# A change to a kernel

A Trainium2 kernel in Tile. Each change is traced through the code before it is run; then its result is given, and at the end why.

## The inputs

From the reference program:

~~~python
D_MODEL = 1024
BATCH = 1
SEQ = 256
DEPTH = 2
GRID_W = 64
CTX_LEN = 256
MIX_WIDTH = D_MODEL
M_HEADS = 4
M_DV = MIX_WIDTH // (2 * M_HEADS)
M_DK = M_DV // 2
M_CHUNK = 128
A_HEADS = 8
A_KV_HEADS = 2
A_GROUP = A_HEADS // A_KV_HEADS
A_DH = (MIX_WIDTH - M_HEADS * M_DV) // A_HEADS
Q_BLOCK = 128
ROPE_THETA = 10000.0
D_FF = ((8 * D_MODEL // 3 + 127) // 128) * 128
N_EXPERTS = 8
TOP_K = 2
D_FF_EXPERT = 7 * D_MODEL // 2
EPS = 1e-6
SPLIT_SIZES = (M_HEADS * M_DK, M_HEADS * M_DK, M_HEADS * M_DV, M_HEADS * M_DV, 4 * M_HEADS,
               A_HEADS * A_DH, A_KV_HEADS * A_DH, A_KV_HEADS * A_DH)
D_IN = sum(SPLIT_SIZES)
kernel_name = 'hybrid_mlstm_gqa_moe_dit_prefix'
_drawn_inputs = setup_inputs
def setup_inputs(seed: int = 0) -> dict:
    key = jax.random.key(seed)
    ks = jax.random.split(key, 26)
    D = D_MODEL
    n_dense = (DEPTH + 1) // 2
    n_moe = DEPTH // 2
    def nrm(k, shape, scale):
        return jax.random.normal(k, shape, jnp.float32) * scale
    f_bias = jnp.linspace(3.0, 6.0, M_HEADS, dtype=jnp.float32)
    mlstm_gate_b = jnp.concatenate([
        nrm(ks[8], (DEPTH, M_HEADS), 0.1),
        f_bias + nrm(ks[9], (DEPTH, M_HEADS), 0.1),
        nrm(ks[10], (DEPTH, M_HEADS), 0.1),
        f_bias + nrm(ks[11], (DEPTH, M_HEADS), 0.1)], axis=-1)
    return {
        'x': nrm(ks[0], (BATCH, SEQ, D), 1.0),
        'c': nrm(ks[1], (BATCH, D), 1.0),
        'ctx': nrm(ks[2], (BATCH, CTX_LEN, D), 1.0),
        'c_ctx': nrm(ks[3], (D,), 1.0),
        'ada_w': nrm(ks[4], (DEPTH, D, 6 * D), 0.5 * D ** -0.5),
        'ada_b': nrm(ks[5], (DEPTH, 6 * D), 0.02),
        'norm1_w': 1.0 + nrm(ks[6], (DEPTH, D), 0.02),
        'norm2_w': 1.0 + nrm(ks[7], (DEPTH, D), 0.02),
        'w_in': nrm(ks[12], (DEPTH, D, D_IN), D ** -0.5),
        'mlstm_gate_b': mlstm_gate_b,
        'mlstm_norm_w': 1.0 + nrm(ks[13], (DEPTH, M_HEADS * M_DV), 0.02),
        'q_norm_w': 1.0 + nrm(ks[14], (DEPTH, A_DH), 0.02),
        'k_norm_w': 1.0 + nrm(ks[15], (DEPTH, A_DH), 0.02),
        'w_out': nrm(ks[16], (DEPTH, MIX_WIDTH, D), MIX_WIDTH ** -0.5),
        'ffn_w_gate': nrm(ks[17], (n_dense, D, D_FF), D ** -0.5),
        'ffn_w_up': nrm(ks[18], (n_dense, D, D_FF), D ** -0.5),
        'ffn_w_down': nrm(ks[19], (n_dense, D_FF, D), D_FF ** -0.5),
        'moe_router': nrm(ks[20], (n_moe, D, N_EXPERTS), D ** -0.5),
        'moe_w_gate': nrm(ks[21], (n_moe, N_EXPERTS, D, D_FF_EXPERT), D ** -0.5),
        'moe_w_up': nrm(ks[22], (n_moe, N_EXPERTS, D, D_FF_EXPERT), D ** -0.5),
        'moe_w_down': nrm(ks[23], (n_moe, N_EXPERTS, D_FF_EXPERT, D), D_FF_EXPERT ** -0.5),
        'final_norm_w': 1.0 + nrm(ks[24], (D,), 0.02),
    }
def setup_inputs(seed=0):
    import zlib
    import numpy as np
    out = dict(_drawn_inputs(seed))
    spreads = {}
    factors = {'norm1_w': 3.885,
     'norm2_w': 4.067,
     'mlstm_norm_w': 6.29,
     'q_norm_w': 8.0,
     'k_norm_w': 8.0,
     'final_norm_w': 2.856}
    for name, (base, spread) in spreads.items():
        noise = np.random.default_rng([zlib.crc32(name.encode()), seed]).standard_normal(out[name].shape)
        drawn = base * np.exp(spread * noise) if base else spread * noise
        out[name] = jnp.asarray(drawn.astype(out[name].dtype))
    for name, factor in factors.items():
        out[name] = (out[name] * factor).astype(out[name].dtype)
    return out
~~~

## The kernel

This version passes the check below. Parts that the changes do not touch are left out, as marked.

~~~python
import math
from contextlib import ExitStack
import numpy as np
import concourse.bass as bass
from concourse import mybir
from concourse._compat import with_exitstack
F32 = mybir.dt.float32
F32R = mybir.dt.float32r
BF = mybir.dt.bfloat16
I32 = mybir.dt.int32
AF = mybir.ActivationFunctionType
ALU = mybir.AluOpType
AX = mybir.AxisListType
PSUM = bass.MemoryType.PSUM
D = 1024
KT = 8
TOK = 512
CTX = 256
EPS = 1e-6
NFF = 22
FCUT = 24
FE = 3584
NE = 8
BIG = 1e30
NRAW = 2
NWH = 5
UB = 4
# ... lines 28 to 35 stand in the diff
NRW = (8, 8)
UNITS = ["g", "k0", "k1", "q0", "q1", "v0", "v1", "v2", "v3",
         "ak", "a0", "o0", "a1", "a2", "a3", "av", "o1", "o2", "o3"]
NU = len(UNITS)
HEAD = 3
ORDER = [0, 1, 4, 5, 2, 6, 7, 3]
TAIL = 3
TAILD = 3
C_ID = 0
C_COS = 128
C_SIN = 384
# ... lines 47 to 57 left out
def tile_hybrid(ctx: ExitStack, tc, a, tap=None):
    nc = tc.nc
    tap = tap or (lambda *_: None)
# ... lines 61 to 63 left out
    psum = [PS.enter_context(tc.tile_pool(name="psum", bufs=1, space=PSUM)), dict(mm=4, ax=4)]
    def ps(tag="ax", dt=F32, name=None):
        return psum[0].tile([128, 512], dt, tag=tag, name=name or f"ps_{tag}", bufs=psum[1][tag])
    def weave(*streams):
        live = [[t, i, g, dt] for i, (g, t, dt) in enumerate(streams)]
# ... lines 69 to 76 left out
    def run(g):
        for _ in g:
            pass
    def step(g, n=1):
        for _ in range(n):
# ... lines 82 to 88 left out
    PA = pa.enter_context(tc.tile_pool(name="pa", bufs=1, side="right", reuse_waits="tile"))
# ... lines 90 to 103 left out
    class Stream:
        def __init__(self, src):
            self.src, self.raw, self.w, self.ahead = src, [], [], 0
        def load(self, p):
            while len(self.raw) <= min(p, self.src.shape[0] - 1):
                t = PW.tile([128, 1024], F32, tag="raw", name="raw", bufs=NRAW)
                nc.sync.dma_start(t, self.src[len(self.raw)])
                self.raw.append(t)
        def ensure(self, p):
            while len(self.w) <= min(p, self.src.shape[0] - 1):
                self.load(len(self.w) + self.ahead)
# ... lines 115 to 117 left out
                act.activation(h, raw, AF.Copy)
                dve.tensor_sub(l, raw, h)
                self.w.append((h, l))
        def tile(self, i):
            self.ensure(i // 8 + 1)
            s = slice(i % 8 * 128, (i % 8 + 1) * 128)
            return [w[:, s] for w in self.w[i // 8]]
    stream = Stream(a["ws"])
    ident = sml[:, 158:286]
# ... lines 127 to 135 left out
    def late_consts():
# ... lines 137 to 139 left out
        dve.tensor_copy(identb, ident)
# ... lines 141 to 152 left out
    def ada(layer, part, pool, tag, n, bufs):
# ... lines 154 to 157 left out
        def load(k):
# ... lines 159 to 164 left out
        def products(o, k, row, first, last):
            for kt in range(KT):
                g = kt % 4
                t, z = w[k][kt * n // KT], kt % (KT // n) * 256
                pe.matmul(o[32 * g:32 * g + 32, 0:256], cz[:, kt, 16 - 2 * row:48 - 2 * row], t[:, z:z + 256],
                          start=(first and kt < 4), stop=(last and kt >= 4), tile_position=(0, 32 * g))
        def sums(o, ks):
            row = P1.tile([128, 256], F32, tag="u", name="adarow", bufs=UB)
            act.activation(row, o[:, 0:256], AF.Copy)
            o = ps("ax", name="adas")
            for i in range(2):
                pe.transpose(o[:, i * 128:(i + 1) * 128], row[:, i * 128:(i + 1) * 128], ident)
# ... lines 177 to 187 left out
        for i, (_, products, sums, k) in enumerate(todo):
            if k == 0:
                o = ps("ax", name="ada")
# ... lines 191 to 199 left out
    def square_add(acc, k, lo, hi=TOK):
        if k == 0:
            act.activation(acc[:, lo:hi], x[k][:, lo:hi], AF.Square)
        else:
            sq = PA.tile([128, TOK], F32, tag="sc", name="sq", bufs=4)
# ... lines 205 to 208 left out
    def rsqrt(pool, v, out, tag):
        n = v.shape[1]
        t = pool.tile([128, n], I32, tag=tag + "t", name="rst", bufs=2)
        y = pool.tile([128, n], F32, tag=tag + "y", name="rsy", bufs=2)
        u = t.bitcast(F32)
        dve.tensor_scalar(t, v.bitcast(I32), 1, None, op0=ALU.logical_shift_right)
        dve.tensor_scalar(y.bitcast(I32), t, -1.0, float(0x5F3759DF), op0=ALU.mult, op1=ALU.add)
        for i in range(3):
            dve.tensor_mul(u, y, y)
            dve.scalar_tensor_tensor(u, u, -0.5, v, op0=ALU.mult, op1=ALU.mult)
            dve.scalar_tensor_tensor(out if i == 2 else y, u, 1.5, y, op0=ALU.add, op1=ALU.mult)
    HALVES = ((0, 256, 1), (256, 512, 0))
    class Stats:
        def __init__(self, acc):
            self.acc, self.b = acc, None
# ... lines 224 to 227 left out
                self.b = ps("ax", name="rbc")
            s = ps("ax", name="ss")
# ... lines 230 to 235 left out
        def spread(self, lo, hi):
            t0, t1 = lo // 128, hi // 128
            for t in range(t0, t1):
                pe.matmul(self.b[:, t * 128:(t + 1) * 128], self.r[:, t - t0:t - t0 + 1].to_broadcast([128, 128]),
                          ident, start=True, stop=True)
# ... lines 241 to 253 left out
    def modulated(A, b, layer, which, halves, ks=range(KT)):
# ... lines 255 to 284 left out
                o[u] = ps("mm", name="mm")
# ... lines 286 to 293 left out
            o[u] = ps("mm", name="mm")
# ... lines 295 to 301 left out
                o[u] = ps("mm", name="mm")
# ... lines 303 to 308 left out
    def mixer(layer, pool, extra):
# ... lines 310 to 316 left out
        first = gemm(units(UNITS[:HEAD]), hp, lambda *z: evacs[0](*z), KT, head=HEAD, halves=not full)
        for _ in range(KT - 1 if full else 2 * KT - 1):
# ... lines 319 to 321 left out
        def tile(name, shape, tag=None, bufs=1, dt=F32):
            return M.tile(shape, dt, name=name, tag=tag or name, bufs=bufs)
        gt = tile("gt", [128, TOK])
# ... lines 325 to 350 left out
        def evac(key, o, *_):
# ... lines 352 to 364 left out
                    pt = ps("ax", name="vT")
# ... lines 366 to 371 left out
            elif key[0] == "a":
# ... lines 373 to 375 left out
                sq = PA.tile([128, TOK], F32, tag="sc", name="sq", bufs=4)
                act.activation(sq[:, lo:], o[:, lo:], AF.Square)
                def sums():
                    if not ssq:
                        ssq.append(ps("ax", name="ssq"))
                    if i == 4:
                        pe.matmul(ssq[0][0:32, :], cs[:, C_SEL - 128 + 32:C_SEL - 128 + 64], sq, start=True, stop=False,
                                  tile_position=(0, 0))
# ... lines 384 to 429 left out
            pt = ps("ax", name="gT")
# ... lines 431 to 453 left out
        def mlstm_head(h):
# ... lines 455 to 457 left out
            for d in range(2):
                r = 32 * d + h
                U = ps("ax", name="U")
# ... lines 461 to 469 left out
                for masked in (False, True):
# ... lines 471 to 475 left out
                    for s in range(4):
                        ts = [t for t in sees(d, s) if (t == s) == masked]
                        for t0, t1 in runs_of(ts):
                            oo = off[d, s, t0]
                            act.activation(Et[:, oo:oo + (t1 - t0) * 128], U[:, t0 * 128:t1 * 128], AF.Exp,
                                           scale=-1.0, bias=gc[:, s, d, h:h + 1])
                    yield
            for ss in ((0,), (1,), (2, 3)):
                p = ps("mm", name="S")
# ... lines 485 to 500 left out
                    op = ps("ax", name="O")
# ... lines 502 to 529 left out
            pt = ps("ax", name="hT")
# ... lines 531 to 545 left out
            pt = ps("ax", name="qkT")
# ... lines 547 to 557 left out
            pt = ps("ax", name="qkr")
# ... lines 559 to 568 left out
                b = ps("ax", name="qb")
# ... lines 570 to 574 left out
                rp = ps("ax", name="rp")
# ... lines 576 to 587 left out
        def attend(j):
            op = None
            segs = ([(0, 2)] if full else []) + [(2, 4)]
            for t0, ns in segs:
                PT = {}
                n = ns * 128
                for hv in range(2):
# ... lines 595 to 603 left out
                                sp[0] = ps("mm", name="sc")
                            s_ = sp[0][:, t * 256:(t + 1) * 256]
                        else:
                            s_ = ps("mm", name="sc")
# ... lines 608 to 614 left out
                    for t in range(2):
# ... lines 616 to 618 left out
                        q = ps("ax", name="pT")
                        for s in range(ns):
                            pe.transpose(q[:, s * 128:(s + 1) * 128], p[:, s * 128:(s + 1) * 128], ident)
                        src = q[:, :n].rearrange("p (s t) -> p s t", s=ns)
                        dst = pt[:, :, t * 128:(t + 1) * 128]
# ... lines 624 to 628 left out
                    op = ps("ax", name="av")
# ... lines 630 to 638 left out
        done = []
# ... lines 640 to 654 left out
        def projections(keys):
            yield from gemm(units(keys), hp, evac, KT)
            flush()
            done.append(True)
        def at():
            while not set(qa_keys) <= ready:
                yield
            yield from qk_norm()
            for j in range(4):
                yield from attend(j)
# ... lines 665 to 668 left out
        run(gg)
        run(qv)
        flush()
        rest = projections(UNITS[9:])
        weave(*zip((rest, ml(), at(), extra), *STEPS[layer]))
    def add_gated(layer, i, m, o, lo, hi):
        for c0, c1, j in HALVES:
            if lo <= c0 < hi:
                dve.scalar_tensor_tensor(x[m][:, c0:c1], o[:, c0:c1], mod(layer, i, j)[:, m:m + 1], x[m][:, c0:c1],
                                         op0=ALU.mult, op1=ALU.add)
# ... lines 679 to 683 left out
    def bridge(p, tail, acc, layer, which, g):
# ... lines 685 to 687 left out
        nxt = base[0] // 8
        step(p, tail)
        stream.ensure(nxt)
        step(p)
        S.sums(0, CTX)
        stream.ensure(nxt + 1)
# ... lines 694 to 696 left out
        run(p)
        stream.ensure(nxt + 2)
# ... lines 699 to 707 left out
    def ffn(acc):
        with tc.tile_pool(name="ff", bufs=1, reuse_waits="tile") as FF:
            f_rhs = [[], []]
            hold = {}
            def evac(key, o, *_):
                kind, m = key
                if kind == "g":
                    s = PA.tile([128, TOK], F32, tag="sc", name="sg", bufs=4)
# ... lines 716 to 722 left out
                act.activation(H, f, AF.Copy)
                dve.tensor_sub(L, f, H)
                f_rhs[m // 11].append((H, L))
            def evac_d(key, o, lo, hi):
                half, m = key
                add_gated(0, 5, m, o, lo, hi)
                if half == 1:
# ... lines 730 to 733 left out
            down = lambda i: [(0, (i, m)) for m in range(KT)]
            yield from gemm(gu[:FCUT], hp, evac, KT, head=HEAD, halves=True)
            yield from gemm(down(0), f_rhs[0], evac_d, 11)
            yield from gemm(gu[FCUT:], hp, evac, KT)
            yield from gemm(down(1), f_rhs[1], evac_d, 11, head=HEAD, tail=TAILD)
    a0, mx = ExitStack(), ExitStack()
    A0 = a0.enter_context(tc.tile_pool(name="a0", bufs=1))
    def mixer_pool(name, before=None):
# ... lines 742 to 748 left out
    load, products, sums = ada(0, 0, lambda: A0, "a0", 1, 6)
    load(0)
    stream.load(1)
    load(1)
    load(2)
    stream.load(2)
    for k in range(3, 6):
        load(k)
# ... lines 757 to 763 left out
    def products0(k):
        o = ps("ax", name="ada")
# ... lines 766 to 770 left out
    for k in range(KT):
# ... lines 772 to 774 left out
        if k + 6 < KT:
            load(k + 6)
        sums(row, [k])
        for j in range(2):
            dve.scalar_tensor_tensor(A[:, k, j:j + 1], mod(0, 1, j)[:, k:k + 1], 1.0, n1[:, 0, k:k + 1],
                                     op0=ALU.add, op1=ALU.mult)
# ... lines 781 to 786 left out
    run(g)
    mx.close()
    acc = [new_acc()]
    p = project(0, 0, acc)
    acc2 = []
    g = ffn(acc2)
    bridge(p, TAIL, acc, 0, 1, g)
    p, g = g, mixer(1, mixer_pool("mix1"), adas(lambda: mx.pool, (1, 1), (1, 2)))
    bridge(p, TAILD, acc2, 1, 0, g)
    run(g)
# ... lines 797 to 807 stand in the diff
                i = len(self.t) % sum(NRW)
# ... lines 809 to 815 stand in the diff
            self.issue(self.n)
            return self.t[self.n - n:self.n]
        def done(self, left):
# ... lines 819 to 827 stand in the diff
    wr0 = P1.tile([128, KT, NE], F32, name="wr0")
    nc.gpsimd.dma_start(wr0, a["router"])
    step(p, HEAD)
    g2 = RW.tile([128, D], F32, name="g2")
    g2c = mod(1, 5, 0)
    for c in range(2):
        o = ps("ax", name="g2p")
        for q in range(4):
            k = 4 * c + q
            pe.matmul(o[:, q * 128:(q + 1) * 128], g2c[:, k:k + 1].to_broadcast([128, 128]), ident,
                      start=True, stop=True)
        act.activation(g2[:, c * 512:(c + 1) * 512], o, AF.Copy)
    zb = RW.tile([128, 512], BF, name="zb")
    nc.gpsimd.memset(zb, 0.0)
    scale, shift = (RW.tile([128, KT], F32, name=n) for n in ("scale", "shift"))
    dve.scalar_tensor_tensor(scale, mod(1, 4, 0), 1.0, n2[:, 1, :], op0=ALU.add, op1=ALU.mult)
# ... lines 844 to 846 left out
    dve.tensor_mul(wr[:, :, 0:NE], wr0, scale.unsqueeze(2).to_broadcast([128, KT, NE]))
    o = ps("ax", name="lc")
    for k in range(KT):
        pe.matmul(o[:, 0:NE], shift[:, k:k + 1].to_broadcast([128, 128]), wr0[:, k, :], start=(k == 0), stop=(k == KT - 1))
    lc = RW.tile([128, NE], F32, name="lc")
    act.activation(lc, o[:, 0:NE], AF.Copy)
    def logits(ks):
        for k in ks:
            g = 32 * (k % 4)
            last = pe.matmul(lg[g:g + 32, 0:256], wr[:, k, :], x[k][:, 256:], start=(k < 4), stop=(k >= 4),
                             tile_position=(0, g))
        return last.ins
    step(p, KT - HEAD + 2)
    lg = ps("mm", name="lg")
    logits(range(4))
    run(p)
# ... lines 863 to 865 left out
    loader.issue(sum(NRW))
    RS = ctx.enter_context(tc.tile_pool(name="rs", bufs=1, reuse_waits="tile"))
    xt = RS.tile([128, 2, D], F32, name="xt")
    ht = RS.tile([128, 2, D], F32, name="ht")
    behind_lg = logits(range(4, KT))
    lgs = P1.tile([128, 256], F32, tag="u", name="lgs", bufs=UB)
    act.activation(lgs, lg[:, 0:256], AF.Copy)
    rms = RS.tile([128, 2], F32, name="rms")
    with tc.issue_after(behind_lg):
        o = ps("ax", name="ss")
# ... lines 876 to 878 left out
        dve.tensor_scalar(v[:, 0:2], o[:, 0:2], 1.0 / D, EPS, op0=ALU.mult, op1=ALU.add)
        rsqrt(P1, v[:, 0:2], rms, "n2")
        lg = ps("mm", name="lgT")
        for t in range(2):
            behind_lg = pe.transpose(lg[:, t * 128:(t + 1) * 128], lgs[:, t * 128:(t + 1) * 128], ident).ins
    def idle(n):
        o = ps("mm", name="idle")
        for _ in range(n):
            pe.matmul(o, zb[:, 0:128], zb, start=True, stop=True)
    with tc.issue_after(behind_lg):
        for t in range(2):
            for c in range(2):
                s = slice(c * 512, (c + 1) * 512)
                p = ps("ax", name="xT")
                for q in range(4):
                    pe_last = pe.transpose(p[:, q * 128:(q + 1) * 128], x[4 * c + q][:, 256 + t * 128:384 + t * 128], ident)
                behind_th = act.activation(ht[:, t, s], p, AF.Copy).ins
                last = pe_last.ins
        with tc.issue_after(last):
            idle(WARM[0])
    sm = lambda n, dt=F32: RS.tile([128, 2, NE], dt, name=n)
    col = lambda n: RS.tile([128, 2], F32, name=n)
    bc = lambda c: c.unsqueeze(2).to_broadcast([128, 2, NE])
    i8 = sml[:, 414:422].unsqueeze(1).to_broadcast([128, 2, NE])
    l0 = sm("l0")
    dve.tensor_reduce(l0, lg[:, 0:256].rearrange("p (t g r) -> p t r g", t=2, g=4)[:, :, 0:NE, :], axis=AX.X, op=ALU.add)
    dve.tensor_mul(l0, l0, bc(rms))
    dve.tensor_add(l0, l0, lc.unsqueeze(1).to_broadcast([128, 2, NE]))
    def pick(src, n):
        m, c = col(n + "m"), col(n + "i")
        o = sm(n + "o")
        dve.reduce_max(m, src, axis=AX.X)
        dve.tensor_tensor(o, src, bc(m), ALU.is_lt)
        dve.scalar_tensor_tensor(o, o, 16.0, i8, op0=ALU.mult, op1=ALU.add)
# ... lines 913 to 917 left out
    dve.scalar_tensor_tensor(l1, o1, -3.0e38, l0, op0=ALU.mult, op1=ALU.add)
# ... lines 919 to 922 left out
    rk = ps("mm", name="rk")
    pe.matmul(rk[:, 0:NE], ltri, selb[:, 0, :], start=True, stop=True)
    pe.matmul(rk[:, NE:2 * NE], ltri, selb[:, 1, :], start=True, stop=False)
    pe.matmul(rk[:, NE:2 * NE], onesb, selb[:, 0, :], start=False, stop=True)
    pe.matmul(rk[:, 2 * NE:3 * NE], onesb, selb[:, 0, :], start=True, stop=False)
    with tc.issue_after(pe.matmul(rk[:, 2 * NE:3 * NE], onesb, selb[:, 1, :], start=False, stop=True).ins):
        idle(WARM[1])
    cnt = RS.tile([128, NE], F32, name="cnt")
    third0 = RS.tile([128, 1], I32, name="third0")
    dve.tensor_copy(cnt, rk[:, 2 * NE:3 * NE])
    dve.tensor_scalar(third0, cnt[:, 0:1], 64.0, None, op0=ALU.is_gt)
    pos = sm("pos")
    dve.tensor_scalar(pos, sel, -4096.0, 4096.0, op0=ALU.mult, op1=ALU.add)
    dve.tensor_add(pos, pos, rk[:, 0:2 * NE].rearrange("p (t e) -> p t e", t=2))
# ... lines 937 to 943 stand in the diff
                                             op0=ALU.is_equal, op1=ALU.mult).ins
        g = XP.tile([128, KT, SLOTS], F32, tag="G", name="G", bufs=2)
        for n in range(2):
            p = ps("ax", name="ga")
            for q in range(4):
                k = 4 * n + q
                for t in range(2):
                    pe.matmul(p[:, q * SLOTS:(q + 1) * SLOTS], ht[:, t, k * 128:(k + 1) * 128], ohr[:, t, :],
                              start=(t == 0), stop=(t == 1))
            for q in range(4):
                k, z = 4 * n + q, p[:, q * SLOTS:(q + 1) * SLOTS]
                if q % 2:
                    dve.tensor_scalar(g[:, k, :], z, scale[:, k:k + 1], shift[:, k:k + 1], op0=ALU.mult, op1=ALU.add)
                else:
# ... lines 958 to 963 stand in the diff
        oht = ohts.pop(0)
        ohts.append(oht)
        dve.tensor_copy(oht[0:SLOTS], p[0:SLOTS, 0:256].rearrange("p (t c) -> p t c", t=2))
        return g, oht
    def scatter(y, oht, wcol):
        ye = XP.tile([128, D], F32, tag="ye", name="ye", bufs=1)
        for s in range(3):
            yc = XP.tile([128, 512], F32, tag="yc", name="yc", bufs=2)
            act.activation(yc[0:64, :], y[s][64:128, :], AF.Copy)
            for n in range(2):
                dve.tensor_add(ye[32 * s:32 * s + 32, n * 512:(n + 1) * 512], y[s][32 * n:32 * n + 32, :],
                               yc[32 * n:32 * n + 32, :])
        z = slice(0, SLOTS)
        dve.tensor_mul(ye[z], ye[z], g2[z])
        act.activation(yh[z], ye[z], AF.Copy)
        dve.tensor_sub(yl[z], ye[z], yh[z])
        def add():
            for n in range(2):
                s = slice(n * 512, (n + 1) * 512)
                for t in range(2):
                    p = ps("ax", name="scat")
                    pe.matmul(p, oht[:, t, :], yh[:, s], start=True, stop=False)
                    pe.matmul(p, oht[:, t, :], yl[:, s], start=False, stop=True)
# ... lines 987 to 996 stand in the diff
                    if first:
                        with c.Else():
                            zero(s)
                else:
                    behind[0] = body(s).ins
        def up(b, g, st, consume):
            w = load.take(KT)
            o = {s: ps("mm", name="up") for s in GROUPS}
            for k0, k1 in zip(UPS, UPS[1:]):
                def body(s):
                    for k in range(k0, k1):
                        for c in range(4):
                            last = pe.matmul(o[s][32 * c:32 * c + 32, 0:SC], g[:, k, 32 * s:32 * s + 32],
                                             w[k][:, c * SC:(c + 1) * SC], start=(k == 0), stop=(k == KT - 1),
                                             tile_position=(0, 32 * c))
                        if s == GROUPS[-1]:
                            load.done(KT - 1 - k)
                    return last
                def zero(s):
                    for c in range(4):
                        pe.matmul(o[s][32 * c:32 * c + 32, 0:SC], zb[:, 0:32], zb[:, 0:SC], start=True, stop=True,
                                  tile_position=(0, 32 * c))
                groups(b, body, zero, k0 == 0)
                if k1 == KT:
                    for s in GROUPS:
                        consume(s, o[s])
                yield
        def down(b, y, e):
            w = {}
            for i0, i1 in zip(DOWNS, DOWNS[1:]):
                for i, t in enumerate(load.take(i1 - i0)):
                    w[i0 + i] = t
                def body(s):
                    for i in range(i0, i1):
                        for par in range(2):
# ... lines 1032 to 1038 stand in the diff
                            load.done(i1 - 1 - i)
                    return last
                def zero(s):
                    for r in range(0, 128, 32):
                        pe.matmul(y[s][r:r + 32, :], zb[:, 0:32], zb, start=True, stop=True, tile_position=(0, r),
# ... lines 1044 to 1049 stand in the diff
                for q in range(4):
                    c = min(128, SC - q * 128)
                    pe.transpose(pt[0:c, q * 128:(q + 1) * 128], hid[s][:, q * 128:q * 128 + c], ident)
                act.activation(e[s][:, 12 * st:12 * st + 12, :], pt[:, 0:384].rearrange("p (q c) -> p q c", c=32), AF.Copy)
                dve.tensor_copy(e[s][64 * st:64 * st + 64, 24:28, :],
                                pt[0:64, 384:512].rearrange("p (q c) -> p q c", c=32))
        pending = None
        nxt = first
        for b in range(len(blocks)):
            (g, oht), nxt = nxt, None
            e = [XP.tile([128, 28, 32], F32, tag=f"e{s}", name=f"e{s}", bufs=1) for s in range(3)]
            hid = {}
            for st in range(2):
                sg = {}
                def gate(s, o):
                    sg[s] = XP.tile([128, SC], F32, tag="sg", name="sg", bufs=3)
                    act.activation(sg[s], o[:, 0:SC], AF.Silu)
                def product(s, o):
                    hid[st, s] = XP.tile([128, SC], F32, tag="hid", name="hid", bufs=3)
                    dve.tensor_mul(hid[st, s], sg[s], o[:, 0:SC])
                u = up(b, g, st, gate)
                step(u)
                if st:
                    with tc.issue_after(behind[0]):
                        turn([hid[0, i] for i in range(3)], e, 0)
                run(u)
                u = up(b, g, st, product)
                for _ in range(2):
                    if not st and pending:
                        with tc.issue_after(behind[0]):
# ... lines 1080 to 1099 stand in the diff
    XP = ctx.enter_context(tc.tile_pool(name="xp", bufs=1, side="right", reuse_waits="tile"))
    yh, yl = (XP.tile([128, D], F32R, name=n) for n in ("yh", "yl"))
    ohts = [XP.tile([128, 2, 128], F32R, name=f"oht{i}") for i in range(2)]
    for z in (yh, yl, *(o.rearrange("p t c -> p (t c)") for o in ohts)):
        with tc.issue_after(behind_th):
            act.activation(z[SLOTS:128, :], zb[SLOTS:128, 0:1].to_broadcast([128 - SLOTS, z.shape[1]]), AF.Copy)
# ... lines 1106 to 1111 stand in the diff
    first = prepare(blocks[0][0])
    with tc.issue_after(behind_oh[0]), tc.issue_after(behind_th):
        grid = lambda n, dt=F32: RS.tile([128, NE, NE], dt, name=n)
        key, rank, turns = (RS.tile([128, NE], F32, name=n) for n in ("key", "rank", "turns"))
        ahead, mine = grid("ahead"), grid("mine")
        rows = lambda v: v.unsqueeze(1).to_broadcast([128, NE, NE])
        cols = lambda v: v.unsqueeze(2).to_broadcast([128, NE, NE])
        e8 = sml[:, 414:422]
        dve.scalar_tensor_tensor(key, cnt, 16.0, e8, op0=ALU.mult, op1=ALU.subtract)
        dve.tensor_scalar(key[:, 0:1], key[:, 0:1], -1.0, -1.0e6, op0=ALU.mult, op1=ALU.add)
        dve.tensor_tensor(ahead, rows(key), cols(key), ALU.is_gt)
        dve.tensor_reduce(rank, ahead, axis=AX.X, op=ALU.add)
        dve.tensor_tensor(mine, cols(sml[:, 422:430]), rows(rank), ALU.is_equal)
        def by_turn(out, v):
            g = RS.tile([128, NE, NE], F32, tag="byt", name="byt", bufs=2)
            dve.tensor_mul(g, mine, rows(v))
            dve.tensor_reduce(out, g, axis=AX.X, op=ALU.add)
        number = RS.tile([128, NE], I32, name="number")
# ... lines 1130 to 1132 left out
        third = RS.tile([128, NE], I32, name="third")
# ... lines 1134 to 1139 left out
        dve.tensor_scalar(e3, e2, 1.0, None, op0=ALU.add)
        dve.reciprocal(rg, e3)
        dve.tensor_mul(e2, e2, rg)
        we, w2 = sm("we"), sm("w2")
        dve.tensor_mul(we, o1, bc(rg))
        dve.tensor_mul(w2, o2, bc(e2))
        dve.tensor_add(we, we, w2)
        for t in range(2):
            by_turn(wet[:, t, :], we[:, t, :])
        cmx = RS.tile([128, 1], F32, name="cmx")
        ovf = RS.tile([128, 1], I32, name="ovf")
        dve.reduce_max(cmx, cnt, axis=AX.X)
        dve.tensor_scalar(ovf, cmx, float(SLOTS), None, op0=ALU.is_gt)
    for p in range(1, NE):
# ... lines 1154 to 1162 stand in the diff
                pe1 = RS.tile([128, 2, 1], F32, name="pe1")
                we1 = RS.tile([128, 2, 1], F32, name="we1")
                dve.tensor_copy(pe1, pos[:, :, bass.ds(e, 1)])
# ... lines 1166 to 1188 stand in the diff
    c[:, C_ID:C_ID + 128] = np.eye(128)
    t = np.arange(256)
    inv = (10000.0 ** (-np.arange(16, dtype=np.float32) / 16)).astype(np.float32)
    ang = np.concatenate([(t // 64).astype(np.float32)[:, None] * inv,
                          (t % 64).astype(np.float32)[:, None] * inv], axis=-1)
    f = (p % 64) // 2
    c[:, C_COS:C_COS + 256] = np.cos(ang).T[f]
    c[:, C_SIN:C_SIN + 256] = np.sin(ang).T[f]
    for j in range(0, 128, 2):
        c[j + 1, C_ROT + j] = -1.0
        c[j, C_ROT + j + 1] = 1.0
# ... lines 1200 to 1213 left out
def _units():
# ... lines 1215 to 1227 left out
    for i in range(4):
        o[f"v{i}"] = off["mv"] + 128 * i + r
        o[f"o{i}"] = off["mo"] + 128 * i + r
        o[f"a{i}"] = off["aq"] + np.concatenate([64 * i + r[:64], 64 * (4 + i) + r[:64]])
# ... lines 1232 to 1234 left out
def _tiles(w, head):
    K, M = w.shape
    t = w.reshape(K // 128, 128, M // 128, 128).transpose(2, 0, 1, 3)
    return np.concatenate([t[:head].swapaxes(0, 1).reshape(-1, 128, 128), t[head:].reshape(-1, 128, 128)])
def layout(i):
    i = {k: np.asarray(v) for k, v in i.items()}
    o = {}
    xa = np.concatenate([i["ctx"][0], i["x"][0]], axis=0)
    o["xT"] = np.ascontiguousarray(xa.T.reshape(8, 128, 512).transpose(1, 0, 2))
    o["cT"] = np.ascontiguousarray(np.stack([i["c"][0], i["c_ctx"]], -1).reshape(8, 128, 2).transpose(1, 0, 2))
    o["adab"] = np.ascontiguousarray(i["ada_b"].reshape(2, 48, 128).transpose(2, 0, 1))
    o["n1"] = np.ascontiguousarray(i["norm1_w"].reshape(2, 8, 128).transpose(2, 0, 1))
    o["n2"] = np.ascontiguousarray(i["norm2_w"].reshape(2, 8, 128).transpose(2, 0, 1))
    o["mn"] = np.ascontiguousarray(i["mlstm_norm_w"].reshape(2, 4, 128).transpose(2, 0, 1))
# ... lines 1249 to 1253 left out
    o["qn"] = np.ascontiguousarray(np.tile(i["q_norm_w"], (1, 2)).T)
    o["kn"] = np.ascontiguousarray(np.tile(i["k_norm_w"], (1, 2)).T)
    c = _consts()
    o["small"] = np.concatenate([o.pop(n).reshape(128, -1) for n in ("cT", "adab", "n1", "n2", "mn", "gb", "qn", "kn")]
                                + [c[:, :128], np.tile(np.concatenate([np.arange(128), np.arange(8), TURNS]), (128, 1))],
                                axis=1).astype(np.float32)
    o["consts"] = np.ascontiguousarray(c[:, 128:])
    o["ada"] = np.ascontiguousarray(i["ada_w"].reshape(2, 8, 128, 3, 2, 8, 128).transpose(0, 3, 5, 2, 1, 4, 6)
                                    ).reshape(2, 3, 8, 128, 2048)
    un = _units()
    win = np.zeros((2, 1024, NU * 128), np.float32)
    for n, u in enumerate(UNITS):
# ... lines 1266 to 1269 left out
    rows = np.concatenate([np.arange(512)] + [np.concatenate([512 + 64 * j + r, 512 + 64 * (4 + j) + r])
                                              for j in range(4)])
    rows = rows.reshape(8, 128)[ORDER].reshape(-1)
    wout = i["w_out"][:, rows, :]
    gu = np.stack([i["ffn_w_gate"][0].reshape(1024, NFF, 128), i["ffn_w_up"][0].reshape(1024, NFF, 128)], axis=2)
    gu = gu.reshape(1024, -1)
    down = i["ffn_w_down"][0].reshape(2, 1408, 1024)
    ws = [_tiles(win[0], HEAD), _tiles(wout[0], HEAD), _tiles(gu[:, :FCUT * 128], HEAD), _tiles(down[0], 0),
          _tiles(gu[:, FCUT * 128:], 0), _tiles(down[1], HEAD), _tiles(win[1], HEAD), _tiles(wout[1], HEAD)]
    ws = np.concatenate(ws).reshape(-1, 8, 128, 128).transpose(0, 2, 1, 3)
    o["ws"] = np.ascontiguousarray(ws).reshape(-1, 128, 1024)
    o["router"] = np.ascontiguousarray(i["moe_router"][0].reshape(8, 128, 8).transpose(1, 0, 2))
    for s, n in (("mg", "moe_w_gate"), ("mu", "moe_w_up")):
        w = i[n][0].reshape(8, 8, 128, 4, 2, SC).transpose(0, 4, 1, 2, 3, 5)
        o[s] = np.ascontiguousarray(w).reshape(8, 2, 8, 128, 4 * SC)
# ... lines 1285 to 1292 stand in the diff
    import concourse.bacc as _bacc
    import concourse.tile as _tile
    from concourse.bass_utils import run_bass_kernel_spmd as _run
    nc = _bacc.Bacc("TRN2", target_bir_lowering=False, num_devices=1)
    arrays, args = {}, {}
    for name, v in layout(inputs).items():
        arrays[f"in_{name}_dram"] = v
        args[name] = nc.dram_tensor(f"in_{name}_dram", v.shape, mybir.dt.from_np(v.dtype), kind="ExternalInput").ap()
    args["out"] = nc.dram_tensor("out_0_dram", (256, 1024), F32, kind="ExternalOutput").ap()
    with _tile.TileContext(nc) as tc:
        tile_hybrid(tc, args)
    r = _run(nc, [arrays], core_ids=[0])
    return r.results[0]["out_0_dram"].reshape(1, 256, 1024)
~~~

## The check

Each version is built for the chip and then run in the instruction-level simulator with its race detector on. The run must end, and the outputs must be finite and agree with the reference within bounds. A version can fail by a data race, a semaphore race, a deadlock, NaN or inf, wrong values, a read of memory that it has not written, or a refusal by the build. The simulator fills memory that was never written with NaN and refuses most reads of bytes that still belong to an earlier tile. Tile gives a tile its slot at its first write; tiles of one tag take their slots in the order in which the code first writes them, while other ready work may be reordered; a deadlock over slots is found when the kernel is built.

## Change 1, to the kernel above

~~~diff
--- before.py
+++ after.py
@@ -28,8 +28,10 @@
 EB = 2
 SLOTS = 96
 GROUPS = (0, 2, 1)
-WARM = (16, 4)
+WARM = (16, 4, 8)
 UPS, DOWNS = (0, 4, 8), (0, 4, 6, 10, 14)
+LASTS = ((0, 4, 7), (0, 4, 6, 7))
+LAST_GROUPS = (2, 0, 1)
 TURNS = (7, 0, 1, 6, 2, 5, 3, 4)
 SC = 448
 STEPS = (((0, 1, 56, 30), (7.5, 3.2, 2.2, 4.6)), ((0, 1, 45, 20), (6, 2.2, 2.2, 4.6)))
@@ -797,11 +799,12 @@
     mx.close()
     RW = ctx.enter_context(tc.tile_pool(name="rw", bufs=1, reuse_waits="tile"))
     class Ahead:
-        def __init__(self, blocks):
+        def __init__(self, blocks, halves=False):
             self.src, self.t, self.n = [], [], 0
-            for up, down in blocks:
+            for i, (up, down, half) in enumerate(blocks):
                 for st in range(2):
                     self.src += [(lambda up=up, w=w, st=st, k=k: up(w, st, k), 4 * SC) for w in range(2) for k in range(KT)]
+                down = half if halves and i == len(blocks) - 1 else down
                 self.src += [(lambda down=down, c=c: down(c), 2048) for c in range(14)]
         def issue(self, upto):
             while len(self.t) < min(upto, len(self.src)):
@@ -809,7 +812,10 @@
                 pool, n = (RW, NRW[0]) if i < NRW[0] else (RX, NRW[1])
                 t = pool.tile([128, 2048], F32, tag="raw", name="rawe", bufs=n)
                 src, c = self.src[len(self.t)]
-                nc.sync.dma_start(t[:, 0:c], src())
+                src, dst = src(), t[:, 0:c]
+                if len(src.shape) == 3:
+                    dst = dst.rearrange("p (i c) -> p i c", i=2)
+                nc.sync.dma_start(dst, src)
                 self.t.append(t)
         def take(self, n):
             self.n += n
@@ -819,9 +825,10 @@
             self.issue(self.n - left + sum(NRW))
     def weights(e):
         return (lambda w, st, k: a[("mg", "mu")[w]][bass.ds(e(), 1), st, k].squeeze(0),
-                lambda c: a["md"][bass.ds(e(), 1), c].squeeze(0))
+                lambda c: a["md"][bass.ds(e(), 1), c // 2, :, :, c % 2].squeeze(0),
+                lambda c: a["md"][bass.ds(e(), 1), c % 7, :, c // 7].squeeze(0))
     turn_of = []
-    loader = Ahead([weights(lambda: 0)] + [weights(lambda p=p: turn_of[p - 1]) for p in range(1, NE)])
+    loader = Ahead([weights(lambda: 0)] + [weights(lambda p=p: turn_of[p - 1]) for p in range(1, NE)], True)
     acc = [new_acc()]
     p = project(1, CTX, acc)
     loader.issue(NRW[0])
@@ -937,7 +944,7 @@
     tap("pos", pos)
     iota = sml[:, 286:414]
     behind_oh = [None]
-    def prepare(poscol):
+    def prepare(poscol, last=False):
         oh, ohr = (XP.tile([128, 2, SLOTS], F32, tag=n, name=n, bufs=1) for n in ("oh", "ohr"))
         for t in range(2):
             behind_oh[0] = dve.tensor_scalar(ohr[:, t, :], iota[:, 0:SLOTS], poscol(t), rms[:, t:t + 1],
@@ -958,6 +965,18 @@
                     act.activation(g[:, k, :], z, AF.Identity, scale=scale[:, k:k + 1], bias=shift[:, k:k + 1])
         for t in range(2):
             dve.tensor_scalar(oh[:, t, :], iota[:, 0:SLOTS], poscol(t), None, op0=ALU.is_equal)
+        if last:
+            oht = XP.tile([128, 3, 2, 128], F32R, name="ohx")
+            for s in range(3):
+                z = XP.tile([128, 512], F32, tag="sg", name="ohz", bufs=3)[:, 0:256].rearrange("p (t c) -> p t c", t=2)
+                for t in range(2):
+                    dve.tensor_copy(z[:, t, :].rearrange("p (j c) -> p j c", j=4),
+                                    oh[:, t, 32 * s:32 * s + 32].unsqueeze(1).to_broadcast([128, 4, 32]))
+                p = ps("ax", name="ohT")
+                for t in range(2):
+                    pe.transpose(p[:, t * 128:(t + 1) * 128], z[:, t, :], ident)
+                act.activation(oht[:, s], p[:, 0:256].rearrange("p (t c) -> p t c", t=2), AF.Copy)
+            return g, oht
         p = ps("ax", name="ohT")
         for t in range(2):
             pe.transpose(p[0:SLOTS, t * 128:(t + 1) * 128], oh[:, t, :], ident)
@@ -987,10 +1006,38 @@
                     dve.scalar_tensor_tensor(xt[:, t, s], p, wcol(t), xt[:, t, s], op0=ALU.mult, op1=ALU.add)
                 yield
         return add()
+    def split_last(y, n):
+        u, h, l = {}, {}, {}
+        for s in LAST_GROUPS:
+            u[s] = XP.tile([128, 512], F32, tag="sg", name="lu", bufs=3)
+            h[s] = yl[:, 512:] if s == 2 else XP.tile([128, KT * SLOTS], F32R, tag="G", name="lh", bufs=2)[:, 0:512]
+            l[s] = (yh[:, 0:512], yh[:, 512:], yl[:, 0:512])[s]
+        for i, s in enumerate(LAST_GROUPS):
+            dve.tensor_mul(u[s], y[s], g2[:, n * 512:(n + 1) * 512])
+            act.activation(h[s], u[s], AF.Copy)
+            for z in {0: (), 1: LAST_GROUPS[0:1], 2: LAST_GROUPS[1:]}[i]:
+                dve.tensor_sub(l[z], u[z], h[z])
+        return h, l
+    def finish(n, half, oht, wcol):
+        h, l = half
+        if not n:
+            xf_tiles()
+        p = [ps("ax", name="scat") for _ in range(2)]
+        for some in (LAST_GROUPS[0:2], LAST_GROUPS[2:]):
+            for t in range(2):
+                for z in some:
+                    pe.matmul(p[t], oht[:, z, t, :], h[z], start=(z == LAST_GROUPS[0]), stop=False)
+                    pe.matmul(p[t], oht[:, z, t, :], l[z], start=False, stop=(z == LAST_GROUPS[2]))
+        s = slice(n * 512, (n + 1) * 512)
+        for t in range(2):
+            dve.scalar_tensor_tensor(xt[:, t, s], p[t], wcol(t), xt[:, t, s], op0=ALU.mult, op1=ALU.add)
+            act.activation(xf[t][n], xt[:, t, s], AF.Square, accum_out=vn[:, t, n:n + 1])
+        for t in range(2):
+            dve.tensor_mul(xf[t][n], xt[:, t, s], fn[:, s])
     def experts(blocks, load, first, flag=None):
         behind, flags = [None], [flag(0)] if flag else None
-        def groups(b, body, zero, first):
-            for s in GROUPS:
+        def groups(b, body, zero, first, order=GROUPS):
+            for s in order:
                 if s == 2 and flags:
                     with tc.If(flags[b] > 0) as c:
                         body(s)
@@ -1032,7 +1079,7 @@
                             for n in range(2):
                                 r = 32 * (2 * par + n)
                                 last = pe.matmul(y[s][r:r + 32, :], e[s][:, 2 * i + par, :],
-                                                 w[i][:, par * 1024 + n * 512:par * 1024 + (n + 1) * 512],
+                                                 w[i][:, n * 1024 + par * 512:n * 1024 + (par + 1) * 512],
                                                  start=(i == 0), stop=(i == 13), tile_position=(0, r),
                                                  skip_group_check=True)
                         if s == GROUPS[-1]:
@@ -1044,6 +1091,36 @@
                                   skip_group_check=True)
                 groups(b, body, zero, i0 == 0)
                 yield
+        def down_last(b, e, finish):
+            for n in range(2):
+                y = [ps(("y", "mm")[n], name="y") for _ in range(3)]
+                w = {}
+                for i0, i1 in zip(LASTS[n], LASTS[n][1:]):
+                    for i, t in enumerate(load.take(i1 - i0)):
+                        w[i0 + i] = t
+                    def body(s):
+                        for i in range(i0, i1):
+                            for j in range(4):
+                                r = 32 * j
+                                last = pe.matmul(y[s][r:r + 32, :], e[s][:, 4 * i + j, :], w[i][:, j * 512:(j + 1) * 512],
+                                                 start=(i == 0), stop=(i == 6), tile_position=(0, r),
+                                                 skip_group_check=True)
+                            if s == LAST_GROUPS[-1]:
+                                load.done(i1 - 1 - i)
+                        return last
+                    def zero(s):
+                        for r in range(0, 128, 32):
+                            pe.matmul(y[s][r:r + 32, :], zb[:, 0:32], zb, start=True, stop=True, tile_position=(0, r),
+                                      skip_group_check=True)
+                    groups(b, body, zero, i0 == 0, LAST_GROUPS)
+                    if n and i0 == 0:
+                        with tc.issue_after(behind[0]):
+                            finish(0, half)
+                    yield
+                half = split_last(y, n)
+            with tc.issue_after(behind[0]):
+                idle(WARM[2])
+                finish(1, half)
         def turn(hid, e, st):
             for s in GROUPS:
                 pt = ps("ax", name="hT")
@@ -1080,20 +1157,25 @@
                             step(pending)
                     step(u)
                 run(u)
-            y = [ps("y", name="y") for _ in range(3)]
-            u = down(b, y, e)
+            last = flag and b == len(blocks) - 1
+            if last:
+                u = down_last(b, e, lambda n, half: finish(n, half, oht, blocks[b][1]))
+            else:
+                y = [ps("y", name="y") for _ in range(3)]
+                u = down(b, y, e)
             step(u)
             with tc.issue_after(behind[0]):
                 turn([hid[1, i] for i in range(3)], e, 1)
             step(u, 2)
             if b + 1 < len(blocks):
                 with tc.issue_after(behind[0]):
-                    nxt = prepare(blocks[b + 1][0])
+                    nxt = prepare(blocks[b + 1][0], flag and b + 1 == len(blocks) - 1)
                     if flags:
                         flags.append(flag(b + 1))
             run(u)
-            pending = scatter(y, oht, blocks[b][1])
-        run(pending)
+            pending = None if last else scatter(y, oht, blocks[b][1])
+        if pending:
+            run(pending)
     p1.close()
     PS.close()
     psum[:] = ctx.enter_context(tc.tile_pool(name="psum2", bufs=1, space=PSUM, reuse_waits="tile")), dict(mm=3, ax=2, y=3)
@@ -1106,6 +1188,12 @@
     with tc.issue_after(behind_th):
         for t in range(2):
             act.activation(xt[:, t, :], ht[:, t, :], AF.Copy)
+    fn = XP.tile([128, D], F32, name="fn")
+    xf = []
+    def xf_tiles():
+        a_ = XP.tile([128, D], F32, tag="ye", name="xf", bufs=1)
+        xf[:] = [[a_[:, 0:512], a_[:, 512:]], [XP.tile([128, 512], F32, tag="yc", name="xf", bufs=2) for _ in range(2)]]
+    vn = RS.tile([128, 2, 2], F32, name="vn")
     post, wet = sm("post"), sm("wet")
     blocks = [((lambda t, p=p: (post if p else pos)[:, t, p:p + 1]), (lambda t, p=p: wet[:, t, p:p + 1]))
               for p in range(NE)]
@@ -1154,9 +1242,27 @@
         turn_of.append(nc.values_load(number[0:1, p:p + 1], engines=(mybir.EngineType.SP,), min_val=0, max_val=NE - 1))
     def flag(p):
         return nc.values_load((third if p else third0)[0:1, p:p + 1], engines=(mybir.EngineType.PE,), min_val=0, max_val=1)
+    nc.gpsimd.dma_start(fn, bass.AP(tensor=a["fn"].tensor, offset=a["fn"].offset, ap=[[0, 128], [1, D]]))
     experts(blocks, loader, first, flag)
+    v = RS.tile([128, 2], F32, name="fv")
+    r = RS.tile([128, 2], F32, name="fr")
+    def final():
+        dve.tensor_scalar(v, vn[:, :, 0], 1.0 / D, EPS, op0=ALU.mult, op1=ALU.add)
+        dve.scalar_tensor_tensor(v, vn[:, :, 1], 1.0 / D, v, op0=ALU.mult, op1=ALU.add)
+        rsqrt(RS, v, r, "fin")
+        for t in range(2):
+            for n in range(2):
+                z = xf[t][n]
+                if n:
+                    dve.tensor_scalar(z, z, r[:, t:t + 1], None, op0=ALU.mult)
+                else:
+                    act.activation(z, z, AF.Copy, scale=r[:, t:t + 1])
+                (nc.scalar, nc.sync)[n].dma_start(a["out"][t * 128:(t + 1) * 128, n * 512:(n + 1) * 512], z)
+    final()
     over = nc.values_load(ovf[0:1, 0:1], min_val=0, max_val=1)
     with tc.If(over > 0):
+        for z in (yh, yl):
+            act.activation(z[SLOTS:128, :], zb[SLOTS:128, 0:1].to_broadcast([128 - SLOTS, D]), AF.Copy)
         with tc.For_i(0, 2, 1):
             dve.tensor_scalar(pos, pos, -float(SLOTS), None, op0=ALU.add)
             with tc.For_i(0, NE, 1) as e:
@@ -1166,23 +1272,13 @@
                 dve.tensor_copy(we1, we[:, :, bass.ds(e, 1)])
                 block = (lambda t: pe1[:, t, :], lambda t: we1[:, t, :])
                 experts([block], Ahead([weights(lambda: e)]), prepare(block[0]))
-    fn = XP.tile([128, D], F32, tag="gt", name="fn", bufs=1)
-    nc.gpsimd.dma_start(fn, bass.AP(tensor=a["fn"].tensor, offset=a["fn"].offset, ap=[[0, 128], [1, D]]))
-    v = RS.tile([128, 2], F32, name="fv")
-    r = RS.tile([128, 2], F32, name="fr")
-    vn = RS.tile([128, 2, 2], F32, name="vn")
-    for n in range(2):
+        xf_tiles()
         for t in range(2):
-            sq = XP.tile([128, 512], F32, tag="sg", name="fsq", bufs=3)
-            act.activation(sq, xt[:, t, n * 512:(n + 1) * 512], AF.Square, accum_out=vn[:, t, n:n + 1])
-    dve.tensor_add(v, vn[:, :, 0], vn[:, :, 1])
-    dve.tensor_scalar(v, v, 1.0 / D, EPS, op0=ALU.mult, op1=ALU.add)
-    rsqrt(RS, v, r, "fin")
-    for t in range(2):
-        for n in range(2):
-            s = slice(n * 512, (n + 1) * 512)
-            dve.scalar_tensor_tensor(xt[:, t, s], xt[:, t, s], r[:, t:t + 1], fn[:, s], op0=ALU.mult, op1=ALU.mult)
-            (nc.sync, nc.scalar)[n].dma_start(a["out"][t * 128:(t + 1) * 128, s], xt[:, t, s])
+            for n in range(2):
+                s = slice(n * 512, (n + 1) * 512)
+                act.activation(xf[t][n], xt[:, t, s], AF.Square, accum_out=vn[:, t, n:n + 1])
+                dve.tensor_mul(xf[t][n], xt[:, t, s], fn[:, s])
+        final()
 def _consts():
     c = np.zeros((128, C_ALL), np.float32)
     p = np.arange(128)
@@ -1285,8 +1381,8 @@
     r = np.arange(128)
     tiles = [g * 2 * SC + st * SC + q * 128 + r for st in range(2) for q in range(3) for g in range(4)]
     tiles += [g * 2 * SC + (r // 64) * SC + 384 + r % 64 for g in range(4)]
-    w = i["moe_w_down"][0][:, np.concatenate(tiles)].reshape(8, 14, 2, 128, 1024).transpose(0, 1, 3, 2, 4)
-    o["md"] = np.ascontiguousarray(w).reshape(8, 14, 128, 2048)
+    w = i["moe_w_down"][0][:, np.concatenate(tiles)].reshape(8, 7, 2, 2, 128, 2, 512).transpose(0, 1, 4, 5, 2, 3, 6)
+    o["md"] = np.ascontiguousarray(w).reshape(8, 7, 128, 2, 2, 1024)
     o["fn"] = np.ascontiguousarray(i["final_norm_w"].reshape(1, 1024))
     return o
 def kernel(**inputs):
~~~

### Trace

1. The hunks, in order.
 - Constants: WARM gains 8; LASTS = ((0,4,7),(0,4,6,7)); LAST_GROUPS = (2,0,1).
 - `Ahead`: a third getter `half` for the last block; a 3-D source gets a matching destination view of the [128,2048] raw tile.
 - `weights`: `md` is indexed as (8,7,128,2,2,1024).
 - `prepare(last)`: new tile `ohx` [128,3,2,128] F32R, with `ohz` under tag sg.
 - `split_last` and `finish`: sg, G, `yh`, `yl`, two ax banks, `xf` (tags ye and yc), `vn`.
 - `groups` takes an order; `down` changes its weight slice; `down_last` uses PSUM tag y, then mm.
 - The block loop chooses `down_last` for the last block and skips its scatter.
 - `fn`, `xf`, `vn` and `final()` are set up; the overflow `If` zeroes the pads again and repeats the tail.
 - The host layout of `md` changes.

2. Host layout. The 28 tiles are reshaped to (8,7,2,2,128,2,512), so tile = 4c+2a+b. The transpose (0,1,4,5,2,3,6) gives [e,c,p,n,a,(b,512)].
 - The ordinary getter `c // 2, :, :, c % 2` yields [128, n, (b,512)], and chunk c holds tiles 2c and 2c+1. The slice `n * 1024 + par * 512` picks tile 2c+par, column half n. For c=13, 4·6+2+1=27. It agrees with `e[s][:, 2 * i + par, :]`.
 - The half getter `c % 7, :, c // 7` yields [128, a, (b,512)]: chunk i of half n holds tiles 4i to 4i+3, and `j * 512` picks tile 4i+j. For i=6, j=3 this is 27. Both are right.

3. Loader counts. `down_last` takes 4+3 and then 4+2+1, 14 in all, which equals the 14 sources. `load.done(i1 - 1 - i)` runs in group LAST_GROUPS[-1] = 1, the last in the order and outside the `If`. `issue` clamps at `len(self.src)`. `mg` and `mu` sources are 2-D after the squeeze and skip the rearrange. This closes.

4. Which parts of `e` does the first piece of `down_last` read? Block 7 reaches these lines:
 `u = down_last(b, e, ...)`, `step(u)`, then `turn([hid[1, i] for i in range(3)], e, 1)`.
 `step(g, n=1)` advances the generator once, to its first `yield`. Before it, n=0 and i0,i1 = 0,4, so `groups` calls `body(s)` for s = 2, 0, 1 at once (`with c.Else()` affects only the zero form). Inside, `for i in range(i0, i1)` and `for j in range(4)` read `e[s][:, 4 * i + j, :]`:
 - i=0: indices 0 to 3
 - i=1: 4 to 7
 - i=2: 8 to 11
 - i=3: 12 to 15

5. Who writes indices 12 to 15? `turn` writes `e[s][:, 12 * st:12 * st + 12, :]` and the lower or upper 64 partitions of 24:28. With st=0, called earlier in the block, it fills 0 to 11 and partitions 0 to 63 of 24 to 27. With st=1 it fills 12 to 23 and partitions 64 to 127 of 24 to 27. The host list agrees: `for st in range(2) for q in range(3) for g in range(4)` puts st=1 at 12 to 23. So 12 to 15 are written only by `turn(..., e, 1)`, which the code issues after `step(u)`.

6. Could another write cover them? `e` is allocated anew per block: `XP.tile([128, 28, 32], ..., tag=f"e{s}", bufs=1)`. Block 7's tile takes the slot of block 6's, and its only writers are the two `turn` calls. Can the scheduler move the write ahead? Tile derives dependencies from traced order, so a read traced first makes the later write wait behind it. The `issue_after(behind[0])` around the turn also puts its PE transposes behind that body. The read of 12 to 15 cannot come after their write.

7. Did the old order have this problem? `down` with DOWNS starting (0,4) reads `2 * i + par` for i up to 3, hence 0 to 7, all from st=0. The new form covers four tiles per chunk, so the same boundary 4 reaches twice as far. The later piece, i=4 to 6, reads 16 to 27 after the turn and is fine, and so is all of n=1.

8. What do the read bytes hold? The same slot bytes were block 6's e data, so the read hits bytes that belong to the earlier tile, or bytes that the new tile never wrote. For s=0 and s=1 the body stands outside any `If`, so this happens on every input. The refused read comes before any comparison of values.

9. The `ohx` selection. `ohz` copies oh's 32 columns four times, and the transpose puts row 32j+c at slot 32s+c. PSUM rows of `y[s]` are 32j+c too, so `oht[:, z, t, :]` sums the four partials. A skipped group 2 gets zeros in all four row strips from `zero`. This closes.

10. `split_last` storage. h[2]=yl[512:], l[2]=yl[:512], l[0] and l[1] are the halves of yh, and h[0] and h[1] take the two G slots; nothing overlaps. The order tuple is () at i=0, l[2] at i=1, l[0] and l[1] at i=2, each after its h. At n=1 the G slots come free because `finish(0, half)` is issued before the second `split_last`. The three `u` tiles fit sg's three bufs.

11. PSUM. mm=3, ax=2 and y=3 make eight banks. Half 0 takes the y banks and half 1 the mm banks, which product has released. `idle` then takes an mm slot freed by the multiplies of `split_last`. `finish` holds both ax banks, each with one start at z=2 and one stop after z=1. No cycle appears.

12. Tail. `fn` is loaded before `experts`; `vn` has all four columns before `final()`. Could the two sets of output DMAs collide if the overflow branch runs? Its new ye and yc tiles wait for the first `final()` DMAs to release those slots, so the old stores have ended. The pads of yh and yl are zeroed again before scatter uses them. `xt` is left unscaled for the branch.

13. Space. The old fn under tag "gt" was already 4096 B, so growth is `ohx`, 3·2·128·4 = 3072 B. Printed tiles live in the expert phase:
 - raw: 16·8192 = 131072
 - g2, zb, scale, shift, lc: 5216
 - xt and ht: 16384
 - other RS tiles: about 2400
 - XP: 8192+2048+1536+6144+4096+4096+6144+5376+10752+4096+3072 = 55552
 - sml: at least 1720

 This comes to about 212344 B. The Trainium skill's SBUF page gives about 208 KiB usable, or 212992 B. The pools of several left-out tiles are not shown, so a refusal for space is possible but cannot be established.

14. Weighing. The layout, selection, banks and tail hold. The certain fault is the first piece of `down_last`: chunk i=3 reads e indices 12 to 15 before `turn(..., e, 1)` has written them, on every schedule and input. The tight space is the main rival, as a build refusal. The forecast is a read of bytes this tile has not written or that still belong to the earlier one.

Verdict before the run: it reads memory that it has not written, or goes out of bounds (chance of passing: 4 in 100).

### Result

The version read memory that it had not written, or went out of bounds.

~~~text
RuntimeError: Attempt to read data for sbuf tensor e0_13875 (id: 1594) accessed memory that's potentially conflicting with
  - e0_13018 (line 1137, id: 1522)
~~~

## Trying a fix

Steps 4, 5 and 8 found it: `e0_13875` is the last block's e tile and `e0_13018` the slot's earlier owner. The first piece must stay below index 12, so `LASTS[0]` must split at 3. `DOWNS` and the pieces of `LASTS[1]` read only written indices.

~~~diff
--- before.py
+++ after.py
@@ -31,5 +31,5 @@
 WARM = (16, 4, 8)
 UPS, DOWNS = (0, 4, 8), (0, 4, 6, 10, 14)
-LASTS = ((0, 4, 7), (0, 4, 6, 7))
+LASTS = ((0, 3, 7), (0, 4, 6, 7))
 LAST_GROUPS = (2, 0, 1)
 TURNS = (7, 0, 1, 6, 2, 5, 3, 4)
~~~

The first piece now reads indices 0 to 11, all written by the turn with st=0; indices 12 to 27 are read after the second turn. The takes are 3+4 and 4+2+1, still 14, and `start` and `stop` stay on chunks 0 and 6. The build passed, so space and slots held. The remaining risk is a fault in `split_last`, `finish` or the tail that the simulator had not yet reached. Chance of passing: 88 in 100.

The patched version passed the check.

The run confirms the cause and the new boundary; the patched version was not run on a chip. The patch cures the fault and gives up only the i = 3 matmuls' place ahead of the second `turn`. "`LASTS[0]` must split at 3" is too strong: a first boundary of 1 or 2 also stays below index 12, and tracing that `turn` before `step(u)` would mend it too. The overflow branch is not shown to have run.

## Why change 1 failed

A read waits for the writes of its bytes traced before it, not for one traced later; a write of the same bytes traced later waits for the read. The simulator also refuses most reads of bytes that still belong to an earlier tile; the check states that second rule and the message reports its breach. Before the change, `down` began with `DOWNS` (0, 4) at two tiles per chunk, so its early piece read indices 0 to 7, all filled. A chip would be harmed: by the code, the i = 3 matmuls multiply older activations by the new weights.

The trace in hindsight. The deciding steps are 4 to 6, and the patched version supports them, since it changes only that boundary and passes.

The doubt about space in step 13 is settled by the builds of both versions: the failing one reached a read in the simulator, and the patched one passed. The total there could not count the tiles in the parts left out.

The bank reasoning and the ordinary tail are supported by the pass in the simulator only. Nothing printed shows that the overflow branch was taken.

To carry over. When a matmul piece is issued ahead of the step that fills the rest of its operand, multiply the piece boundary by the tiles read per chunk and compare it with what has been written; regrouping from two tiles to four per chunk moves that limit.
